# A change to a kernel

A Trainium2 kernel in Tile for eight cores. Each change is traced through the code before it is run; then its result is given, and at the end why.

## The inputs

From the reference program:

~~~python
D_MODEL = 1024
BATCH = 1
SEQ = 512
DEPTH = 2
A_HEADS = 4
A_NOPE = 64
A_ROPE = 32
A_V = 64
Q_LORA = 192
KV_LORA = 128
ROPE_THETA = 10000.0
B_HEADS = 4
B_DIM = 64
DILATED_PATTERNS = ((128, 1), (512, 4), (2048, 16))
DIL_BLOCK = 128
C_HEADS = 4
C_DIM = 64
IDX_HEADS = 8
IDX_DIM = 32
IDX_TOPK_MAX = 256
D_HEADS = 4
D_QK = 32
D_V = 64
BRANCH_WIDTH = 256
MIX_WIDTH = 4 * BRANCH_WIDTH
NUM_BUCKETS = 32
MAX_DISTANCE = 2048
BIAS_HEADS = B_HEADS + C_HEADS + D_HEADS
Q_BLOCK = 128
NEG_INF = -1e30
EPS = 1e-6
SPLIT_SIZES = (
    Q_LORA, KV_LORA, A_ROPE, BRANCH_WIDTH,
    BRANCH_WIDTH, BRANCH_WIDTH, BRANCH_WIDTH, BRANCH_WIDTH,
    BRANCH_WIDTH, BRANCH_WIDTH, BRANCH_WIDTH, IDX_HEADS * IDX_DIM, IDX_DIM, IDX_HEADS, BRANCH_WIDTH,
    2 * D_HEADS * D_QK, 2 * D_HEADS * D_QK, D_HEADS * D_V, BRANCH_WIDTH,
)
IN_COLS = sum(SPLIT_SIZES)
kernel_name = "hybrid_mla_dilated_dsa_diff_parallel_heads"
_drawn_inputs = setup_float32
def setup_float32(seed: int = 0) -> dict:
    key = jax.random.key(0)
    ks = jax.random.split(key, 12)
    nrm = jax.random.normal
    return {
        "x": nrm(ks[0], (BATCH, SEQ, D_MODEL), jnp.float32),
        "w_in": nrm(ks[1], (DEPTH, D_MODEL, IN_COLS), jnp.float32) * D_MODEL ** -0.5,
        "w_out": nrm(ks[2], (DEPTH, MIX_WIDTH, D_MODEL), jnp.float32) * MIX_WIDTH ** -0.5,
        "norm_pre": 1.0 + 0.05 * nrm(ks[3], (DEPTH, D_MODEL), jnp.float32),
        "norm_post": 1.0 + 0.05 * nrm(ks[4], (DEPTH, D_MODEL), jnp.float32),
        "mla_q_norm": 1.0 + 0.05 * nrm(ks[5], (DEPTH, Q_LORA), jnp.float32),
        "mla_kv_norm": 1.0 + 0.05 * nrm(ks[6], (DEPTH, KV_LORA), jnp.float32),
        "mla_w_uq": nrm(ks[7], (DEPTH, Q_LORA, A_HEADS * (A_NOPE + A_ROPE)), jnp.float32) * Q_LORA ** -0.5,
        "mla_w_ukv": nrm(ks[8], (DEPTH, KV_LORA, A_HEADS * (A_NOPE + A_V)), jnp.float32) * KV_LORA ** -0.5,
        "diff_lambda": 0.1 * nrm(ks[9], (DEPTH, 4, D_QK), jnp.float32),
        "diff_subln": 1.0 + 0.05 * nrm(ks[10], (DEPTH, D_V), jnp.float32),
        "rel_bias": 0.5 * nrm(ks[11], (NUM_BUCKETS, BIAS_HEADS), jnp.float32),
    }
def setup_float32(seed=0):
    import zlib
    import numpy as np
    out = dict(_drawn_inputs(seed))
    spreads = {}
    factors = {'mla_q_norm': 3.823}
    for name, (base, spread) in spreads.items():
        noise = np.random.default_rng([zlib.crc32(name.encode()), seed]).standard_normal(out[name].shape)
        drawn = base * np.exp(spread * noise) if base else spread * noise
        out[name] = jnp.asarray(drawn.astype(out[name].dtype))
    for name, factor in factors.items():
        out[name] = (out[name] * factor).astype(out[name].dtype)
    return out
def setup_inputs():
    return {k: jnp.asarray(v).astype(jnp.bfloat16) for k, v in setup_float32(0).items()}
~~~

## The kernel

This version passes the check below. Parts that the changes do not touch are left out, as marked.

~~~python
import math
import numpy as np
import ml_dtypes
from concourse import mybir
import concourse.bass as bass
ALU = mybir.AluOpType
ACT = mybir.ActivationFunctionType
AX = mybir.AxisListType.X
F32 = mybir.dt.float32
BF16 = mybir.dt.bfloat16
NEG = -1e30
EPS = 1e-6
# ... lines 13 to 24 left out
def _consts():
# ... lines 26 to 31 left out
    mult = (d <= 128).astype(np.int64) + (d % 4 == 0) + (d % 16 == 0)
    e[32] = np.where(d < 0, NEG, 0.0)
    lg = np.where(mult > 0, np.log(np.maximum(mult, 1)), NEG)
# ... lines 35 to 53 left out
    for b in range(8):
        for t, m in enumerate((co, si)):
# ... lines 56 to 78 left out
def kernel(tc, ins, outs):
# ... lines 80 to 82 left out
    RG = [list(range(8))]
# ... lines 84 to 89 left out
    with (
        tc.sbuf_pool(name="cst", bufs=1) as cst,
# ... lines 92 to 94 left out
        tc.sbuf_pool(name="rot", bufs=2) as rot,
# ... lines 96 to 101 left out
    ):
        def mm_ps():
            return pmm.tile([128, 512], F32, name="mm")
        def tp_ps():
            return ptp.tile([128, 4, 128], F32, name="tp")
        def sm_ps():
            return po.tile([128, 512], F32, name="o")
        dma = nc.sync.dma_start
        adma = nc.scalar.dma_start
        def halves(t, src):
            for c in range(2):
                dma(out=t[64 * c:64 * c + 64, :], in_=src[c])
        h_sb = cst.tile([128, 512], F32, name="h_sb")
        xb = cst.tile([128, 512], BF16, name="xb")
        small = cst.tile([128, 228], F32, name="small")
        pairf = small[:, 64:192]
        epsb = small[:, 29:30]
        eye = cst.tile([128, 384], BF16, name="eye")
        ident, flip, dup = eye[:, 0:128], eye[:, 128:256], eye[:, 256:384]
        gpre, gpost = [None, None], [None, None]
        def gain(dst, src, L, nm, q):
            a = cst.tile([128, 512], BF16, name=f"{nm}{L}")
            for c in range(2):
                q(out=a[64 * c:64 * c + 64, :], in_=src[L, 512 * c:512 * c + 512].partition_broadcast(64))
            dst[L] = a
        W1, WK4, W2, WKR, WT, WUQ, WUKV, GB, GQ, WO, WC = ([None, None] for _ in range(11))
# ... lines 128 to 170 left out
        def load_wt(L, blocks):
            if WT[L] is None:
                WT[L] = wp.tile([128, 8, 640], BF16, name="wt")
            for c0, blk in blocks:
                dma(out=WT[L][:, :, blk * 64:blk * 64 + 64], in_=wv[L][:, :, bass.ds(c0 + 64 * hd, 64)])
# ... lines 176 to 184 left out
        def prep_wu(L):
# ... lines 186 to 189 left out
            nc.gpsimd.tensor_scalar(out=GQ[L][:, 3:4], in0=GB[L][:, 3:4], scalar1=0.2 + 0.6 * math.exp(-0.3 * L), scalar2=None, op0=ALU.mult)
# ... lines 191 to 202 left out
            wo = wq.tile([128, 8, 1024], BF16, name="wo")
# ... lines 204 to 206 left out
                dma(out=wo[64:128, i:i + 1, :], in_=hdn(256)[:, i:i + 1, :])
            for i in range(2):
                dma(out=wo[:, 4 + i, :], in_=w_out[L, 768 + 128 * i:896 + 128 * i, :])
                dma(out=wo[:, 6 + i, :], in_=w_out[L, 512 + 128 * i:640 + 128 * i, :])
            WO[L] = wo
        for c in range(2):
            dma(out=xb[64 * c:64 * c + 64, :], in_=x[0, :, 512 * c:512 * c + 512])
        gain(gpre, ins["norm_pre"], 0, "gpre", nc.gpsimd.dma_start)
        adma(out=small[:], in_=csm[:, :])
        dma(out=eye[:], in_=ceye[:, :])
        load_w1(0)
        pid = nc.partition_id()
        par = pid // 4
        hd = pid % 4
        e_sb = cst.tile([35, FL + FC], BF16, name="e_sb")
        dma(out=e_sb[:, 0:FL], in_=ce[:, bass.ds(64 - 64 * par, FL)])
        dma(out=e_sb[:, FL:FL + FC], in_=ce[:, bass.ds(512 - 128 * hd - 64 * par, FC)])
        rball = cst.tile([32, 12], BF16, name="rball")
        dma(out=rball[:], in_=ins["rel_bias"][:, :])
        rb = cst.tile([35, 36], BF16, name="rb")
        load_w2(0)
        cm = cst.tile([128, 512], BF16, name="cm")
        dma(out=cm[:], in_=ccm[bass.ds(256 * hd + 128 * par, 128), :])
        rk = cst.tile([128, 2, 64], F32, name="rk")
        rq = cst.tile([128, 256], F32, name="rq")
        lamp = cst.tile([128, 2, 128], BF16, name="lamp")
        tab = cst.tile([128, 5, 512], BF16, name="tab")
        tabr = wk.tile([128, 5, 512], BF16, name="tabr")
        f_dr = dr.tile([96, 576], BF16, name="f_dr")
        ones = cst.tile([128, 128], BF16, name="ones")
        nc.vector.memset(ones[:], 1.0)
        y_send = cst.tile([128, 8, 2, 64], BF16, name="y_send")
        nc.vector.memset(y_send[:], 0.0)
# ... lines 240 to 255 stand in the diff
            nc.vector.tensor_scalar(out=e[:, 0:n], in0=e[:, 0:n], scalar1=1e30, scalar2=1.0, op0=ALU.min, op1=ALU.add)
            return e[:, 0:n]
        def sig2(ev):
            nc.scalar.activation(ev, ev, ACT.Ln)
            nc.scalar.activation(ev, ev, ACT.Exp, scale=-1.0)
        def layer(L, order):
            S = {}
            w1, w2 = W1[L], W2[L]
            own = {}
            cc_ = {}
            us = wk.tile([128, 8, 64], BF16, name="us")
            kia = wk.tile([128, 8, 64], BF16, name="kia")
            ut = wk.tile([128, 8, 8, 64], BF16, name="ut")
            xs = wk.tile([128, 7, 64], BF16, name="xs")
            xall = wk.tile([128, 7, 8, 64], BF16, name="xall")
            y_all = wk.tile([128, 8, 2, 64], BF16, name="y_all")
            ukeys = [ut[:, :, k, :].rearrange("a (p j) f -> a j p f", p=2) for k in range(8)]
# ... lines 273 to 279 stand in the diff
                for k in range(4):
                    nc.tensor.transpose(ut_ps[:, k, :], u[:, k * 128:(k + 1) * 128], ident)
                nc.vector.tensor_copy(us[:].rearrange("a (c k) f -> a k c f", c=2), ut_ps[:].rearrange("a k (c f) -> a k c f", c=2))
            def open_x():
                cx = tc.collective(replica_groups=RG, shared_outs=[kia[:], ut[:], xall[:]], sems=3)
                cc_["x"] = (cx, cx.__enter__())
            def ki():
                ip = sm_ps()
                for k in range(8):
                    nc.tensor.matmul(ip[:, 0:64], lhsT=WK4[L][:, k, :, :].rearrange("a b c -> a (b c)"), rhs=us[:, k, :], start=(k == 0), stop=(k == 7))
                kio = wk.tile([128, 64], BF16, name="kio")
                nc.vector.tensor_copy(kio[:], ip[:, 0:64])
                cx, cc = cc_["x"]
                i0 = cc.remote_dma_broadcast_einops(kia[:], kio[:], remote_sem=cc.sems[0], repeat="R p f -> S p R f")
                cc.wait_inc(cc.sems[0], i0, acquire=[kia[:]])
            def send_u():
                cx, cc = cc_["x"]
                i1 = cc.remote_dma_broadcast_einops(ut[:], us[:], remote_sem=cc.sems[1], repeat="R p k f -> S p R k f")
                cc.wait_inc(cc.sems[1], i1, acquire=[ut[:]])
            def send_x():
                cx, cc = cc_["x"]
                inc = cc.remote_dma_broadcast_einops(xall[:], xs[:], remote_sem=cc.sems[2], repeat="R p k f -> S p k R f")
                cc.wait_inc(cc.sems[2], inc, acquire=[xall[:]])
                cx.__exit__(None, None, None)
            def open_y():
                cx = tc.collective(replica_groups=RG, shared_outs=[y_all[:]], sems=1)
                cc_["y"] = (cx, cx.__enter__())
            def send_y():
                cx, cc = cc_["y"]
                inc = cc.remote_dma_broadcast_einops(y_all[:], y_send[:], remote_sem=cc.sems[0], rearrange="R p S k f -> S p R k f")
                cc.wait_inc(cc.sems[0], inc, acquire=[y_all[:]])
                cx.__exit__(None, None, None)
            def qi():
                ip = mm_ps()
# ... lines 314 to 316 left out
                own["qi"] = wk.tile([128, 2, 64], BF16, name="qi")
                nc.scalar.copy(own["qi"][:].rearrange("a b c -> a (b c)"), ip[:, 0:128])
                wi_ps = mm_ps()
# ... lines 320 to 325 left out
                nc.vector.tensor_tensor(out=aw[:], in0=wi_ps[:, 0:4], in1=s5[:], op=ALU.mult)
                dg = wk.tile([128, 4, 128], BF16, name="dg")
                for i in range(4):
                    nc.vector.tensor_scalar(out=dg[:, i, :], in0=dup, scalar1=s5[:, i:i + 1], scalar2=None, op0=ALU.mult)
                own["aw"], own["dg"] = aw, dg
            def proj_own(ps, o, m, c, w, a):
                for k in range(8):
                    nc.tensor.matmul(ps[o:o + m, c:c + 64], lhsT=w[:, k, a:a + m], rhs=us[:, k, :], start=(k == 0), stop=(k == 7))
            def oa1():
# ... lines 335 to 342 left out
            def oa2():
                ap_ = own["ap"]
                sqx = wk.tile([128, 192], BF16, name="sqx")
                nc.scalar.activation(sqx[:], ap_[:, 0:192], ACT.Square)
                own["sqx"] = sqx
            def oa2b():
                sqx = own["sqx"]
                ms = sm_ps()
                nc.tensor.matmul(ms[:, 0:64], lhsT=ones[:], rhs=sqx[:, 0:64], start=True, stop=True)
                nc.tensor.matmul(ms[:, 64:128], lhsT=ones[:], rhs=sqx[:, 64:128], start=True, stop=False)
                nc.tensor.matmul(ms[:, 64:128], lhsT=ones[0:64, :], rhs=sqx[0:64, 128:192], start=False, stop=True)
                rsx = wk.tile([128, 128], F32, name="rsx")
                nc.scalar.activation(rsx[:, 0:64], ms[:, 0:64], ACT.Ln, bias=epsb, scale=1.0 / 128)
                nc.scalar.activation(rsx[:, 64:128], ms[:, 64:128], ACT.Ln, bias=epsb, scale=1.0 / 192)
                nc.scalar.activation(rsx[:], rsx[:], ACT.Exp, scale=-0.5)
                own["rsx"] = rsx
            def oa3():
                ap_, rsx, gq = own["ap"], own["rsx"], GQ[L]
                t1 = rot.tile([128, 2, 64], F32, name="t1")
                nc.vector.tensor_tensor(out=t1[64:128], in0=ap_[64:128, 128:256].rearrange("a (b c) -> a b c", b=2), in1=rk[64:128], op=ALU.mult)
                nc.vector.scalar_tensor_tensor(out=xs[:, 0, :], in0=ap_[:, 0:64], scalar=gq[:, 2:3], in1=rsx[:, 0:64], op0=ALU.mult, op1=ALU.mult)
                nc.vector.scalar_tensor_tensor(out=xs[:, 1, :], in0=ap_[:, 64:128], scalar=gq[:, 0:1], in1=rsx[:, 64:128], op0=ALU.mult, op1=ALU.mult)
                nc.vector.scalar_tensor_tensor(out=xs[0:64, 2, :], in0=ap_[0:64, 128:192], scalar=gq[0:64, 1:2], in1=rsx[0:64, 64:128], op0=ALU.mult, op1=ALU.mult)
                nc.vector.tensor_tensor(out=xs[64:128, 2, :], in0=t1[64:128, 0, :], in1=t1[64:128, 1, :], op=ALU.add)
            def oc():
                cp = mm_ps()
                for i in range(4):
                    proj_own(cp, 0, 128, 64 * i, WC[L], 256 + 128 * i)
                own["ocp"] = cp
            def oc2():
                cp = own["ocp"]
                nc.scalar.copy(xs[:, 3:7, :].rearrange("a b c -> a (b c)"), cp[:, 0:256])
            def cq1():
                cp = mm_ps()
                for i in range(2):
                    proj_own(cp, 0, 128, 64 * i, WC[L], 128 * i)
                    proj_own(cp, 0, 128, 128 + 64 * i, WC[L], 768 + 128 * i)
                qc = wk.tile([128, 2, 64], BF16, name="qc")
                nc.scalar.mul(qc[:].rearrange("a b c -> a (b c)"), cp[:, 0:128], 0.125)
                own["qc"], own["cp"] = qc, cp
                own["sgc"] = sig1(cp[:, 128:256], 128, "sg")
            def cq2():
                sig2(own["sgc"])
                gC = wk.tile([128, 128], F32, name="gC")
                nc.vector.tensor_tensor(out=gC[:], in0=own["cp"][:, 128:256], in1=own["sgc"], op=ALU.mult)
                own["gC"] = gC
            def logits():
                kin = kia[:].rearrange("a (p j) f -> a j p f", p=2)
                rl = wk.tile([128, 4, 512], BF16, name="rl")
                for i in range(4):
                    l_ps = mm_ps()
                    for c in range(2):
                        r = 32 * ((2 * i + c) % 4)
                        nc.tensor.matmul(l_ps[64 * c:64 * c + 64, :], lhsT=own["qi"][r:r + 32, i // 2, :], rhs=kin[r:r + 32], start=True, stop=True)
                    if i % 2 == 0:
                        nc.scalar.activation(rl[:, i, :], l_ps[:], ACT.Relu, scale=own["aw"][:, i:i + 1])
                    else:
                        nc.vector.tensor_scalar(out=rl[:, i, :], in0=l_ps[:], scalar1=own["aw"][:, i:i + 1], scalar2=0.0, op0=ALU.mult, op1=ALU.max)
                own["rl"] = rl
            def score():
                sc_ps = mm_ps()
                for i in range(4):
                    nc.tensor.matmul(sc_ps[:], lhsT=own["dg"][:, i, :], rhs=own["rl"][:, i, :], start=(i == 0), stop=(i == 3))
                own["sc_ps"] = sc_ps
            T = {}
            def init1():
                sc_ps = own["sc_ps"]
                sc = wk.tile([128, 512], F32, name="sc")
                scb = wk.tile([128, 512], BF16, name="scb")
                mx = wk.tile([128, 4], F32, name="mx")
                nc.vector.tensor_tensor_reduce(out=sc[:], in0=sc_ps[:], in1=cm[:], scale=1.0, scalar=-3e38, op0=ALU.add, op1=ALU.max, accum_out=mx[:, 0:1])
                nc.scalar.copy(scb[:], sc[:])
                T.update(sc=sc, scb=scb, mx=mx)
            def init2():
                sc_ps, mx = own["sc_ps"], T["mx"]
                nc.vector.tensor_reduce(out=mx[:, 1:2], in_=sc_ps[:], axis=AX, op=ALU.min)
                nc.vector.scalar_tensor_tensor(out=mx[:, 2:3], in0=mx[:, 0:1], scalar=mx[:, 1:2], in1=small[:, 19:20], op0=ALU.subtract, op1=ALU.max)
                dk = wk.tile([128, 16], F32, name="dk")
                nc.vector.tensor_scalar(out=dk[:], in0=small[:, 0:16], scalar1=mx[:, 2:3], scalar2=None, op0=ALU.mult)
                th = rot.tile([128, 3], F32, name="th")
                nc.vector.tensor_scalar(out=th[:], in0=dk[:, 0:3], scalar1=mx[:, 1:2], scalar2=None, op0=ALU.add)
                T.update(lo=mx[:, 1:2], th=th, dk=dk)
            def rc_(i):
                th, scb, dk, lo = T["th"], T["scb"], T["dk"], T["lo"]
                ct = rot.tile([128, 3], F32, name="ct")
                ja = rot.tile([128, 512], BF16, name="ja")
                nc.scalar.activation(ja[:], scb[:], ACT.Sign, scale=-1.0, bias=th[:, 2:3], accum_out=ct[:, 2:3])
                for c in range(2):
                    jd = rot.tile([128, 512], BF16, name="jd")
                    nc.vector.tensor_scalar(out=jd[:], in0=scb[:], scalar1=th[:, c:c + 1], scalar2=None, op0=ALU.is_lt, op1=ALU.add, accum_out=ct[:, c:c + 1])
                pre = rot.tile([128, 4], F32, name="pre")
                if i < NR - 1:
                    nc.vector.tensor_scalar(out=pre[:, 0:3], in0=dk[:, 4 * i + 4:4 * i + 7], scalar1=lo, scalar2=None, op0=ALU.add)
                else:
                    nc.vector.tensor_tensor(out=pre[:, 0:1], in0=dk[:, 4 * i + 3:4 * i + 4], in1=lo, op=ALU.add)
                gg = rot.tile([128, 3], BF16, name="gg")
                nc.vector.tensor_tensor(out=gg[:], in0=ct[:], in1=small[:, 16:19], op=ALU.is_le)
                n_ps = sm_ps()
                for c in range(3):
                    nc.tensor.matmul(n_ps[:, 0:1], lhsT=dup, rhs=gg[:, c:c + 1], start=(c == 0), stop=(c == 2))
                T.update(pre=pre, n=n_ps)
            def rt_(i):
                pre, n_ps, dk, lo = T["pre"], T["n"], T["dk"], T["lo"]
                dl = dk[:, 4 * i + 3:4 * i + 4]
                th = rot.tile([128, 3], F32, name="th")
                if i < NR - 1:
                    nc.vector.scalar_tensor_tensor(out=th[:], in0=n_ps[:, 0:1].to_broadcast([128, 3]), scalar=dl, in1=pre[:, 0:3], op0=ALU.mult, op1=ALU.add)
                    lo2 = rot.tile([128, 1], F32, name="lo")
                    nc.vector.scalar_tensor_tensor(out=lo2[:], in0=n_ps[:, 0:1], scalar=dl, in1=lo, op0=ALU.mult, op1=ALU.add)
                    T["lo"] = lo2[:]
                else:
                    nc.vector.scalar_tensor_tensor(out=th[:, 0:1], in0=n_ps[:, 0:1], scalar=dl, in1=pre[:, 0:1], op0=ALU.mult, op1=ALU.add)
                T["th"] = th
            def f1():
                hb = wk.tile([128, 512], BF16, name="hb")
                gc = wk.tile([128, 1], F32, name="gc")
                nc.vector.tensor_scalar(out=hb[:], in0=T["scb"][:], scalar1=T["th"][:, 0:1], scalar2=None, op0=ALU.is_ge, op1=ALU.add, accum_out=gc[:])
                yy = wk.tile([128, 512], F32, name="yy")
                nc.vector.scalar_tensor_tensor(out=yy[:], in0=hb[:], scalar=-3e38, in1=T["sc"][:], op0=ALU.mult, op1=ALU.add)
                zz = rot.tile([128, 8], F32, name="zz")
                nc.vector.tensor_scalar(out=zz[:], in0=small[:, 20:28], scalar1=gc[:], scalar2=127.5, op0=ALU.add, op1=ALU.is_ge)
                T.update(yy=yy, zz=zz)
            def f2():
                m8 = rot.tile([128, 8], F32, name="m8")
                nc.vector.max(out=m8[:], in_=T["yy"][:])
                nc.vector.scalar_tensor_tensor(out=m8[:], in0=T["zz"][:], scalar=3.2e38, in1=m8[:], op0=ALU.mult, op1=ALU.add)
                nc.vector.match_replace(out=T["yy"][:], in_to_replace=m8[:], in_values=T["yy"][:], imm_value=-3e38)
            def f3():
                msk = wk.tile([128, 512], BF16, name="msk")
                nc.vector.tensor_scalar(out=msk[:].rearrange("a (p j f) -> a j p f", p=2, j=4), in0=T["yy"][:].rearrange("a (j p f) -> a j p f", p=2, j=4), scalar1=-2e38, scalar2=NEG, op0=ALU.is_gt, op1=ALU.mult)
                own["msk"] = msk
            k_bd = wk.tile([128, 512], BF16, name="k_bd")
            q_bd = wk.tile([128, 256], BF16, name="q_bd")
            gate = wk.tile([128, 512], F32, name="gate")
            def keys(nm, a, k0, k1):
                if k0 == 0:
                    own[nm] = mm_ps()
                for k in range(k0, k1):
                    nc.tensor.matmul(own[nm][:], lhsT=WT[L][:, k, a:a + 128], rhs=ukeys[k], start=(k == 0), stop=(k == 7))
            def kb2():
                keys("kb", 0, 4, 8)
            def kbe():
                nc.scalar.copy(k_bd[:], own["kb"][:])
            def qb():
                ps = mm_ps()
                for k in range(8):
                    nc.tensor.matmul(ps[:, 0:256], lhsT=WT[L][:, k, 256:384], rhs=utq(k), start=(k == 0), stop=(k == 7))
                nc.scalar.activation(q_bd[:], ps[:, 0:256], ACT.Identity, scale=small[:, 28:29])
            def vb2():
                keys("vb", 128, 4, 8)
                vt = wk.tile([128, 512], BF16, name="vt")
                nc.scalar.copy(vt[:], own["vb"][:])
                own["vt"] = vt
            def vb3():
                t_ps = ptp.tile([128, 4, 128], BF16, name="vtp", tag="tp")
                for j in range(4):
                    nc.tensor.transpose(t_ps[:, j, :], own["vt"][:, j * 128:(j + 1) * 128], ident)
                v = wk.tile([128, 4, 128], BF16, name="v_bd")
                nc.vector.tensor_copy(v[:], t_ps[:])
                own["v_bd"] = v
            def gt(i):
                ps = mm_ps()
                for k in range(8):
                    nc.tensor.matmul(ps[:, 0:256], lhsT=WT[L][:, k, 384 + 128 * i:512 + 128 * i], rhs=utq(k), start=(k == 0), stop=(k == 7))
                own["g", i] = ps
                own["sg", i] = sig1(ps[:, 0:256], 256, "sg")
            def gt2(i):
                sig2(own["sg", i])
                nc.vector.tensor_tensor(out=gate[:, 256 * i:256 * i + 256], in0=own["g", i][:, 0:256], in1=own["sg", i], op=ALU.mult)
            def softmax(s_ps, n, bias, l_ap, pr):
                s_sb = rot.tile([128, 512], F32, name="s_sb")
                nm = rot.tile([128, 1], F32, name="nm")
                nc.vector.tensor_tensor_reduce(out=s_sb[:, 0:n], in0=s_ps[:, 0:n], in1=bias, scale=-1.0, scalar=3e38, op0=ALU.add, op1=ALU.min, accum_out=nm[:])
                nc.scalar.activation(pr[:, 0:n], s_sb[:, 0:n], ACT.Exp, scale=-1.0, bias=nm[:], accum_out=l_ap)
            PR, LL, RR = {}, {}, {}
            def sm(b, t):
                q, k, br = {"B": (q_bd[0:64], k_bd[0:64], 1), "D": (q_bd[64:96], k_bd[64:96], 2), "E": (q_bd[96:128], k_bd[96:128], 2),
                            "A": (own.get("q_a"), own.get("k_a"), 0)}[b]
                if t == 0:
                    PR[b] = wk.tile([128, 768], BF16, name="pr" + b)
                    LL[b] = wk.tile([128, 2], F32, name="l" + b)
                    RR[b] = wk.tile([128, 2], F32, name="r" + b)
                n = 256 * (t + 1)
                s_ps = mm_ps()
                nc.tensor.matmul(s_ps[:, 0:n], lhsT=q[:, t * 128:(t + 1) * 128], rhs=k[:, 0:n], start=True, stop=True)
                softmax(s_ps, n, tab[:, br, 512 - n:512], LL[b][:, t:t + 1], PR[b][:, 256 * t:256 * t + n])
            def rec(b):
                nc.vector.reciprocal(RR[b][:], LL[b][:])
                if b == "E":
                    nc.vector.tensor_scalar(out=RR[b][:], in0=RR[b][:], scalar1=nlam[:, L:L + 1], scalar2=None, op0=ALU.mult)
            def diag(r_ap):
                d = rot.tile([128, 128], BF16, name="diag", bufs=8)
                nc.vector.tensor_scalar(out=d[:], in0=ident, scalar1=r_ap, scalar2=None, op0=ALU.mult)
                return d
            PT = {}
            own["o"] = None
            DG = {}
            def dgs(bs):
                for t in range(2):
                    for b in bs:
                        DG[b, t] = diag(RR[b][:, t:t + 1])
            def wa(bs, t):
                n = 2 * (t + 1)
                t_ps = tp_ps() if t == 0 else mm_ps()[:].rearrange("a (b c) -> a b c", b=4)
                ds_ = [DG[b, t] for b in bs]
                for j in range(n):
                    for i, b in enumerate(bs):
                        nc.tensor.matmul(t_ps[:, j, :], lhsT=PR[b][:, 256 * t + 128 * j:256 * t + 128 * j + 128], rhs=ds_[i][:], start=(i == 0), stop=(i == len(bs) - 1))
                pt = rot.tile([128, 4, 128], BF16, name="pt", bufs=4)
# ... lines 552 to 556 left out
            def wb(bs, t):
                if own["o"] is None:
                    own["o"] = pout.tile([128, 512], F32, name="ops")
# ... lines 560 to 565 left out
            def dn1():
                sqd = rot.tile([64, 256], BF16, name="sqd")
                nc.scalar.activation(sqd[:], own["o"][0:64, 256:512], ACT.Square)
                ms = mm_ps()
                nc.tensor.matmul(ms[:, 0:256], lhsT=ones[0:64, :], rhs=sqd[:], start=True, stop=True)
                rs = rot.tile([128, 256], F32, name="rs")
                nc.scalar.activation(rs[:], ms[:, 0:256], ACT.Ln, bias=epsb, scale=1.0 / 64)
                nc.scalar.activation(rs[:], rs[:], ACT.Exp, scale=-0.5)
                own["rs"] = rs
            def dn2():
                nc.vector.tensor_tensor(out=own["rs"][:], in0=own["rs"][:], in1=gate[:, 256:512], op=ALU.mult)
                nc.vector.scalar_tensor_tensor(out=y_send[:, bass.ds(4 * par, 4), 1, :], in0=own["o"][:, 256:512].rearrange("a (j f) -> a j f", j=4), scalar=GQ[L][:, 3:4], in1=own["rs"][:].rearrange("a (j f) -> a j f", j=4), op0=ALU.mult, op1=ALU.mult)
            def yab():
                nc.vector.tensor_tensor(out=y_send[:, bass.ds(4 * par, 4), 0, :], in0=own["o"][:, 0:256].rearrange("a (j f) -> a j f", j=4), in1=gate[:, 0:256].rearrange("a (j f) -> a j f", j=4), op=ALU.mult)
            def ka():
                k_a = wk.tile([128, 512], BF16, name="k_a")
                nc.gpsimd.tensor_copy(k_a[64:128, :].rearrange("a (h p x) -> a h p x", h=2, p=2), xall[64:128, 2, :, :].rearrange("a (p h b) f -> a h p (b f)", p=2, h=2))
                ps = mm_ps()
                nc.tensor.matmul(ps[0:64, :], lhsT=WUKV[L][:, 0:64], rhs=xall[:, 0, :, :].rearrange("a (p h b) f -> a h p (b f)", p=2, h=2), start=True, stop=True)
                nc.scalar.copy(k_a[0:64, :], ps[0:64, :])
                own["k_a"] = k_a
            def qa():
                q_a = wk.tile([128, 256], BF16, name="q_a")
                ps = mm_ps()
                for i, n in ((0, 128), (1, 64)):
                    nc.tensor.matmul(ps[:, 0:256], lhsT=WUQ[L][0:n, i, 0:128], rhs=xall[0:n, 1 + i, bass.ds(4 * par, 4), :], start=(i == 0), stop=(i == 1))
                nc.vector.tensor_tensor(out=q_a[64:128, :], in0=ps[64:128, 0:256], in1=rq[64:128, :], op=ALU.mult)
                nc.scalar.mul(q_a[0:64, :], ps[0:64, 0:256], 96 ** -0.5)
                own["q_a"] = q_a
            def va():
                v_a = wk.tile([128, 4, 64], BF16, name="v_a")
                ps = mm_ps()
                for j, r0 in enumerate((0, 4, 2, 6)):
                    nc.tensor.matmul(ps[:, j * 64:(j + 1) * 64], lhsT=xall[:, 0, r0:r0 + 2, :].rearrange("a b f -> a (b f)"), rhs=WUKV[L][:, 64:128], start=True, stop=True)
                nc.scalar.copy(v_a[:].rearrange("p a b -> p (a b)"), ps[:, 0:256])
                own["v_a"] = v_a
            def vc(g):
                t_ps = ptp.tile([128, 4, 128], BF16, name="vtp", tag="tp")
                for j in range(4):
                    nc.tensor.transpose(t_ps[:, j, :], xall[:, 5 + g, 2 * j:2 * j + 2, :].rearrange("a b f -> a (b f)"), ident)
# ... lines 606 to 608 left out
            def cs1(g):
                s_ps = mm_ps()
                for c in range(2):
                    nc.tensor.matmul(s_ps[64 * c:64 * c + 64, :], lhsT=own["qc"][64 * c:64 * c + 64, g, :], rhs=xall[64 * c:64 * c + 64, 3 + g, :, :], start=True, stop=False)
# ... lines 613 to 615 left out
                    own["lc"] = wk.tile([128, 4], F32, name="lc")
                    own["yC"] = wk.tile([128, 2, 64], BF16, name="yC")
                softmax(s_ps, 512, tab[:, 3 + g, :], own["lc"][:, g:g + 1], own["prC"][:, g, :])
            def cd(g):
                nc.vector.reciprocal(own["lc"][:, 2 + g:3 + g], own["lc"][:, g:g + 1])
                d = rot.tile([128, 128], BF16, name="diagc")
                nc.vector.tensor_scalar(out=d[:], in0=ident, scalar1=own["lc"][:, 2 + g:3 + g], scalar2=None, op0=ALU.mult)
                own[f"dc{g}"] = d
            def cs2(g):
                t_ps = tp_ps()
                for j in range(4):
                    nc.tensor.matmul(t_ps[:, j, :], lhsT=own["prC"][:, g, 128 * j:128 * j + 128], rhs=own[f"dc{g}"][:], start=True, stop=True)
                pt = rot.tile([128, 4, 128], BF16, name="pt", bufs=4)
                nc.vector.tensor_copy(pt[:, 0:2, :], t_ps[:, 0:2, :])
                nc.scalar.copy(pt[:, 2:4, :], t_ps[:, 2:4, :])
                PT["C", g] = pt
            def cs3(g):
                oc_ = mm_ps()
                for j in range(4):
                    for c in range(2):
                        nc.tensor.matmul(oc_[64 * c:64 * c + 64, 0:64], lhsT=own[f"vc{g}"][:, j, 64 * c:64 * c + 64], rhs=PT["C", g][:, j, 64 * c:64 * c + 64], start=(j == 0), stop=(j == 3))
                nc.vector.tensor_tensor(out=own["yC"][:, g, :], in0=oc_[:, 0:64], in1=own["gC"][:, 64 * g:64 * g + 64], op=ALU.mult)
            def outp(i0, i1):
                if i0 == 0:
                    yq = wk.tile([128, 6, 64], BF16, name="yq")
                    nc.vector.tensor_copy(yq[:, 0:4, :], y_all[:, bass.ds(4 * par, 4), 0, :])
                    for c in range(2):
                        a = slice(64 * c, 64 * c + 64)
                        cp = nc.vector.tensor_copy if c else nc.scalar.copy
                        cp(yq[a, 4:6, :], y_all[a, bass.ds(4 * par, 4), 1, :].rearrange("a (i t) f -> a t i f", t=2)[:, c])
                    own["yq"] = yq
                    own["ops"] = pout.tile([128, 512], F32, name="ops")
                for i in range(i0, i1):
# ... lines 649 to 660 stand in the diff
                    nc.vector.tensor_copy(rb[0:32, b:b + 1], rball[:, bass.ds(c0 + hd, 1)])
                nc.vector.tensor_copy(rb[0:32, 4:8], rball[:, 4:8])
            def tabf():
                f_sb = cst.tile([96, 576], BF16, name="f_sb")
                fp, fq = mm_ps(), mm_ps()
                for g, a in enumerate((192, 64, FL)):
                    w = rb[:, 4:36] if g == 2 else rb[:, 0:32]
                    nc.tensor.matmul(fp[32 * g:32 * g + 32, 0:512], lhsT=w, rhs=e_sb[:, a:a + 512], start=True, stop=True)
                    nc.tensor.matmul(fq[32 * g:32 * g + 32, 0:64], lhsT=w, rhs=e_sb[:, a + 512:a + 576], start=True, stop=True)
                nc.vector.tensor_copy(f_sb[:, 512:576], fq[0:96, 0:64])
                nc.scalar.copy(f_sb[:, 0:512], fp[0:96, 0:512])
                adma(out=f_dr[:], in_=f_sb[:])
            def gath(c):
                v = f_dr[:]
                for j in range(2):
                    if not c:
                        src = bass.AP(v.tensor, v.offset + 32 * j * 576, [[1, 64], [576, 3], [1, 512]])
                        dma(out=tabr[64 * j:64 * j + 64, 0:3, :], in_=src)
                    else:
                        src = bass.AP(v.tensor, v.offset + (64 + j) * 576, [[1, 64], [2 * 576, 2], [1, 512]])
                        dma(out=tabr[64 * j:64 * j + 64, 3:5, :], in_=src)
            def tb(b):
                fp = mm_ps()
                nc.tensor.matmul(fp[:], lhsT=flip, rhs=tabr[:, b, :], start=True, stop=True)
                if b in (1, 2):
                    nc.scalar.copy(tab[:, b, :], fp[:])
                elif b == 0:
                    for h in range(2):
                        nc.scalar.copy(tab[:, 0, 256 * h:256 * h + 256].rearrange("a (p b f) -> a b p f", p=2, b=2),
                                       fp[:, 256 * h:256 * h + 256].rearrange("a (b p f) -> a b p f", p=2, b=2))
                else:
                    nc.scalar.copy(tab[:, b, :].rearrange("a (p j f) -> a j p f", p=2, j=4), fp[:].rearrange("a (j p f) -> a j p f", p=2, j=4))
            def lam1():
                pr = rot.tile([128, 4, 32], F32, name="lpr")
                sm_ = rot.tile([128, 2, 2], F32, name="lsm")
                lv = lamp[:].rearrange("p m (a b c) -> p (m a) b c", a=2, b=2)
                nc.vector.tensor_tensor(out=pr[:], in0=lv[:, :, 0, :], in1=lv[:, :, 1, :], op=ALU.mult)
                nc.vector.tensor_reduce(out=sm_[:].rearrange("p m a -> p (m a)"), in_=pr[:], axis=AX, op=ALU.add)
                nc.scalar.activation(sm_[:], sm_[:], ACT.Exp)
                own["lsm"] = sm_
            def lam2():
                sm_ = own["lsm"]
                for M in range(2):
                    nc.vector.scalar_tensor_tensor(out=nlam[:, M:M + 1], in0=sm_[:, M, 1:2], scalar=-(0.8 - 0.6 * math.exp(-0.3 * M)), in1=sm_[:, M, 0:1], op0=ALU.add, op1=ALU.subtract)
# ... lines 705 to 713 left out
            def ld2b():
                nc.vector.memset(WT[0][:, 0, 256:258], 0.0)
# ... lines 716 to 720 left out
                gain(gpost, ins["norm_post"], 0, "gpost", dma)
# ... lines 722 to 728 left out
                gain(gpost, ins["norm_post"], 1, "gpost", dma)
            def ld3():
                load_wc(1, True)
                load_wc(1, False)
            def ld4():
# ... lines 734 to 739 left out
                nc.gpsimd.dma_start(out=lamp[:].rearrange("p a b -> p (a b)"), in_=ins["diff_lambda"][:, :, :].flatten().partition_broadcast(128))
            def pw1():
                prep_w1(0)
            def pgq():
                prep_gq(L)
            def pwu():
                prep_wu(L)
            F = dict(norm=norm, ki=ki, qi=qi, oa1=oa1, oa2=oa2, oa3=oa3, oc=oc, X=send_x, cq1=cq1, cq2=cq2, logits=logits, score=score,
                     f1=f1, f2=f2, f3=f3, kb1=lambda: keys("kb", 0, 0, 4), kb2=kb2, qb=qb, vb1=lambda: keys("vb", 128, 0, 4), vb2=vb2, vb3=vb3,
                     dn1=dn1, dn2=dn2, yab=yab, ka=ka, qa=qa, va=va, Yo=open_y, Y=send_y, post=post, tabf=tabf, lam1=lam1, lam2=lam2,
                     o6=lambda: outp(0, 6), o8=lambda: outp(6, 8), ld1=ld1, ld2=ld2, ld3=ld3, ld4=ld4, pw2=pw2, pgq=pgq, pld=pld, pw1=pw1, open=open_x, rbp=rbp, kbe=kbe, gd=lambda: gt(1), gab=lambda: gt(0), gd2=lambda: gt2(1), gab2=lambda: gt2(0), i1=init1, i2=init2, pwu=pwu, U=send_u, oa2b=oa2b, oc2=oc2, ld2b=ld2b)
            for i in range(NR):
                F[f"r{i}c"] = lambda i=i: rc_(i)
                F[f"r{i}t"] = lambda i=i: rt_(i)
            for b in "ABDE":
                F["R" + b] = lambda b=b: rec(b)
                for t in range(2):
                    F[f"{b}{t}"] = lambda b=b, t=t: sm(b, t)
            for bs in ("A", "B", "DE"):
                for t in range(2):
                    F[f"wa{bs}{t}"] = lambda bs=bs, t=t: wa(bs, t)
                    F[f"dg{bs}"] = lambda bs=bs: dgs(bs)
                    F[f"wb{bs}{t}"] = lambda bs=bs, t=t: wb(bs, t)
            for g in range(2):
                F[f"vc{g}"] = lambda g=g: vc(g)
                F[f"Cd{g}"] = lambda g=g: cd(g)
                for i, f in enumerate((cs1, cs2, cs3)):
                    F[f"C{i + 1}{g}"] = lambda g=g, f=f: f(g)
            for b in range(5):
                F[f"tb{b}"] = lambda b=b: tb(b)
            for s in order.split():
                F[s]()
        layer(0, '''
            open pw1 norm ki pld U pgq ld1 rbp qi tabf ld2 pw2 logits oa1 oa2 score oa2b oc i1 oa3 oc2 X ld2b pwu i2
# ... lines 774 to 807 stand in the diff
~~~

## The check

Each version is built for the chip and then run in the instruction-level simulator with its race detector on. The run must end, and the outputs must be finite and agree with the reference within bounds. A version can fail by a data race, a semaphore race, a deadlock, NaN or inf, wrong values, a read of memory that it has not written, or a refusal by the build. The simulator fills memory that was never written with NaN and refuses most reads of bytes that still belong to an earlier tile. Tile gives a tile its slot at its first write; tiles of one tag take their slots in the order in which the code first writes them, while other ready work may be reordered; a deadlock over slots is found when the kernel is built. The race detector takes semaphore waits and drains, with what follows from them, as order. Queue order serves between TensorE's matmuls and transposes, except in the row-tile case below; on another engine it does not order a compute instruction's write after an earlier compute instruction's read, whatever the distance. It also counts as data races, when nothing orders them, two engines on one PSUM bank and 32-partition quadrant, reads included; two matmuls from different row tiles of one tiling mode into one bank and quadrant; and two Pool instructions in which different Q7 cores both read or both write the same 16 partitions, the cores being counted from each operand's start partition. A wait on an engine's compute instruction covers its earlier compute instructions. Most reads of SBUF or PSUM bytes last written under another tensor's name are refused, padding included.

## Change 1, to the kernel above

~~~diff
--- before.py
+++ after.py
@@ -240,16 +240,17 @@
         load_gq(0, nc.gpsimd.dma_start)
         nc.gpsimd.tensor_copy(h_sb[:], xb[:])
         nlam = cst.tile([128, 2], F32, name="nlam")
-        yn = [None]
-        def row_rstd(src, n):
-            jk = rot.tile([128, 512], BF16, name="jk")
-            st = rot.tile([128, 3], F32, name="st")
-            nc.scalar.activation(jk[:], src, ACT.Square, accum_out=st[:, 0:1])
+        st4 = cst.tile([128, 4], F32, name="st4")
+        nxt = {}
+        def pair_sum(a, b):
             ps = sm_ps()
-            nc.tensor.matmul(ps[:, 0:1], lhsT=pairf, rhs=st[:, 0:1], start=True, stop=True)
-            nc.scalar.activation(st[:, 1:2], ps[:, 0:1], ACT.Ln, bias=epsb, scale=1.0 / n)
-            nc.scalar.activation(st[:, 2:3], st[:, 1:2], ACT.Exp, scale=-0.5)
-            return st[:, 2:3]
+            nc.tensor.matmul(ps[:, 0:b - a], lhsT=pairf, rhs=st4[:, a:b], start=True, stop=True)
+            return ps
+        def rstd(src, nm):
+            st = rot.tile([128, 2], F32, name=nm)
+            nc.scalar.activation(st[:, 0:1], src, ACT.Ln, bias=epsb, scale=1.0 / 1024)
+            nc.scalar.activation(st[:, 1:2], st[:, 0:1], ACT.Exp, scale=-0.5)
+            return st[:, 1:2]
         def sig1(ps_ap, n, name):
             e = rot.tile([128, 512], F32, name=name)
             nc.scalar.activation(e[:, 0:n], ps_ap, ACT.Exp, scale=-1.0)
@@ -273,7 +274,11 @@
             utq = lambda k: ut[:, bass.ds(4 * par, 4), k, :]
             def norm():
                 hv = xb if L == 0 else h_sb
-                rs0 = row_rstd(hv[:], 1024)
+                if L == 0:
+                    jk = rot.tile([128, 512], BF16, name="jk")
+                    nc.scalar.activation(jk[:], xb[:], ACT.Square, accum_out=st4[:, 3:4])
+                    nxt["rs"] = rstd(pair_sum(3, 4)[:, 0:1], "st0")
+                rs0 = nxt["rs"]
                 u = wk.tile([128, 512], BF16, name="u")
                 nc.vector.scalar_tensor_tensor(out=u[:], in0=hv[:], scalar=rs0, in1=gpre[L][:], op0=ALU.mult, op1=ALU.mult)
                 ut_ps = ptp.tile([128, 4, 128], BF16, name="utp", tag="tp")
@@ -649,12 +654,27 @@
                     for c in range(2):
                         nc.tensor.matmul(own["ops"][64 * c:64 * c + 64, :], lhsT=own["yq"][:, i, :] if i < 6 else own["yC"][:, i - 6, :], rhs=WO[L][:, i, 512 * c:512 * c + 512], start=(i == 0), stop=(i == 7))
             def post():
-                rs2 = row_rstd(own["ops"][:], 1024)
-                y = wk.tile([128, 512], F32, name="yn")
-                nc.vector.scalar_tensor_tensor(out=y[:], in0=own["ops"][:], scalar=rs2, in1=gpost[L][:], op0=ALU.mult, op1=ALU.mult)
-                if L == 0:
-                    nc.vector.tensor_tensor(out=h_sb[:], in0=h_sb[:], in1=y[:], op=ALU.add)
-                yn[0] = y
+                ops = own["ops"]
+                jk = rot.tile([128, 512], BF16, name="jk")
+                nc.scalar.activation(jk[:], ops[:], ACT.Square, accum_out=st4[:, 0:1])
+                z = wk.tile([128, 512], F32, name="z")
+                nc.vector.tensor_tensor(out=z[:], in0=ops[:], in1=gpost[L][:], op=ALU.mult)
+                ps = pair_sum(0, 1)
+                if L == 1:
+                    nxt.update(z=z, a=rstd(ps[:, 0:1], "st1"))
+                    return
+                a_ = rstd(ps[:, 0:1], "st1")
+                jz = rot.tile([128, 512], BF16, name="jk")
+                nc.scalar.activation(jz[:], z[:], ACT.Square, accum_out=st4[:, 1:2])
+                hz = wk.tile([128, 512], F32, name="yy")
+                nc.vector.tensor_tensor_reduce(out=hz[:], in0=h_sb[:], in1=z[:], scale=2.0, scalar=0.0, op0=ALU.mult, op1=ALU.add, accum_out=st4[:, 2:3])
+                p2 = pair_sum(1, 4)
+                sq = rot.tile([128, 4], F32, name="sq")
+                nc.vector.tensor_copy(sq[:, 0:3], p2[:, 0:3])
+                nc.vector.scalar_tensor_tensor(out=sq[:, 3:4], in0=sq[:, 0:1], scalar=a_, in1=sq[:, 1:2], op0=ALU.mult, op1=ALU.add)
+                nc.vector.scalar_tensor_tensor(out=sq[:, 3:4], in0=sq[:, 3:4], scalar=a_, in1=sq[:, 2:3], op0=ALU.mult, op1=ALU.add)
+                nc.vector.scalar_tensor_tensor(out=h_sb[:], in0=z[:], scalar=a_, in1=h_sb[:], op0=ALU.mult, op1=ALU.add)
+                nxt["rs"] = rstd(sq[:, 3:4], "st0")
             def rbp():
                 nc.vector.tensor_copy(rb[:], small[0:35, 192:228])
                 for b, c0 in ((1, 0), (2, 8)):
@@ -774,34 +794,33 @@
             r0c kb1 r0t lam1
             r1c kb2 r1t lam2
             r2c kbe r2t
-            r3c ka r3t tb2 qa va f1 Yo qb tb1 D0 D1 f2 E0 E1 tb0 f3 vb1 vb2 B0 B1 vc0 vb3 A0 A1 RD RE dgDE waDE0 waDE1 RB dgB gd wbDE0 wbDE1 waB0 waB1 vc1 RA dgA dn1 gab
-            wbB0 wbB1 gd2 waA0 waA1 gab2 wbA0 wbA1 dn2 yab Y
-            ld3 tb3 tb4 cq1 cq2 C10 C11 o6 Cd0 Cd1 C20 C21 C30 C31 o8 post
+            r3c ka r3t tb2 qa va f1 Yo qb tb1 D0 D1 f2 E0 E1 tb0 f3 vb1 vb2 B0 B1 vc0 vb3 A0 A1 RD RE dgDE waDE0 waDE1 RB dgB gd wbDE0 wbDE1 tb3 waB0 waB1 vc1 cq1 RA dgA dn1 gab tb4
+            wbB0 wbB1 gd2 waA0 waA1 cq2 gab2 wbA0 wbA1 dn2 yab Y
+            ld3 C10 C11 o6 Cd0 Cd1 C20 C21 C30 C31 o8 post
         ''')
         prep_w1(1)
         prep_w2(1)
         prep_gq(1)
         prep_wu(1)
         layer(1, '''
-            open norm ki U ld4 qi oa1 oa2 oa2b oc oa3 oc2 X cq1 logits kb1 cq2 score kb2 kbe i1 qb i2
-            r0c vb1 r0t
-            r1c D0 D1 vb2 r1t
-            r2c E0 E1 vb3 r2t
-            r3c B0 B1 ka qa va RD RE r3t dgDE waDE0 f1 Yo A0 waDE1 A1 RB dgB gd f2 wbDE0 wbDE1 waB0 waB1 dn1 gab RA dgA wbB0 wbB1 gd2 waA0 gab2 vc0 waA1 wbA0 wbA1 dn2 yab Y
-            f3 C10 C11 vc1 o6 Cd0 Cd1 C20 C21 C30 C31 o8 post
+            open norm ki U ld4 qi logits oa1 score oa2 oa2b oc i1 oa3 oc2 X i2
+            r0c kb1 r0t
+            r1c kb2 r1t
+            r2c kbe qb r2t
+            r3c D0 D1 vb1 r3t ka f1 Yo vb2 E0 E1 qa va f2 vb3 B0 B1 f3 A0 A1 RD RE dgDE waDE0 waDE1 RB dgB gd wbDE0 wbDE1 waB0 waB1 cq1 vc0 vc1 RA dgA dn1 gab
+            wbB0 wbB1 gd2 cq2 waA0 waA1 gab2 wbA0 wbA1 dn2 yab Y
+            C10 C11 o6 Cd0 Cd1 C20 C21 C30 C31 o8 post
         ''')
-        yn = yn[0]
+        hall = [wk.tile([128, 8, 256], BF16, name=f"hall{q}", tag="ut" if q else "xall") for q in range(2)]
+        with tc.collective(replica_groups=RG, shared_outs=[hall[0][:], hall[1][:]], sems=2) as cc:
+            for q in range(2):
+                cs = slice(256 * q, 256 * q + 256)
+                ho = wk.tile([128, 256], BF16, name=f"ho{q}")
+                nc.vector.scalar_tensor_tensor(out=ho[:], in0=nxt["z"][:, cs], scalar=nxt["a"], in1=h_sb[:, cs], op0=ALU.mult, op1=ALU.add)
+                inc = cc.remote_dma_broadcast_einops(hall[q][:], ho[:], remote_sem=cc.sems[q], repeat="R p f -> S p R f")
+                cc.wait_inc(cc.sems[q], inc, acquire=[hall[q][:]])
         for q in range(2):
-            cs = slice(256 * q, 256 * q + 256)
-            ho = wk.tile([128, 256], BF16, name=f"ho{q}")
-            nc.vector.tensor_tensor(out=ho[:], in0=h_sb[:, cs], in1=yn[:, cs], op=ALU.add)
-            hall = wk.tile([128, 8, 256], BF16, name=f"hall{q}", tag="ut" if q else "xall")
-            with tc.collective(replica_groups=RG, shared_outs=[hall[:]], sems=1) as cc:
-                (recv,) = cc.sems
-                inc = cc.remote_dma_broadcast_einops(hall[:], ho[:], remote_sem=recv, repeat="R p f -> S p R f")
-                cc.wait_inc(recv, inc, acquire=[hall[:]])
-            for p in range(2):
-                for c in range(2):
-                    eng = nc.sync if p == 0 else nc.scalar
-                    o0 = 512 * c + 256 * q
-                    eng.dma_start(out=out[0, :, :].rearrange("(j p r) d -> p r j d", p=2, r=64)[p][:, :, o0:o0 + 256], in_=hall[64 * c:64 * c + 64, 4 * p:4 * p + 4, :])
+            for i, eng in enumerate(((nc.sync, nc.scalar, nc.gpsimd, nc.sync), (nc.gpsimd, nc.scalar, nc.sync, nc.scalar))[q]):
+                p, c = i // 2, i % 2
+                o0 = 512 * c + 256 * q
+                eng.dma_start(out=out[0, :, :].rearrange("(j p r) d -> p r j d", p=2, r=64)[p][:, :, o0:o0 + 256], in_=hall[q][64 * c:64 * c + 64, 4 * p:4 * p + 4, :])
~~~

### Trace

1. The hunks in order.
   - Setup: `row_rstd` gives way to `st4` ([128,4] fp32, pool `cst`), the dict `nxt`, `pair_sum` (tag `o`, PSUM) and `rstd` (rot tags `st0`, `st1`).
   - `norm`: the sum of squares is formed only for L=0, into `st4[:,3:4]`; L=1 takes `nxt["rs"]`.
   - `post`: `z` replaces `yn`; adds `jk` twice, `hz` (tag `yy`), `sq`, and columns 0 to 2 of `st4`.
   - Layer 0 order: `tb3`, `tb4`, `cq1`, `cq2` move before `Y`.
   - Layer 1 order: `logits` to `B1`, `cq1`, `cq2`, `vc0`, `vc1`, `f3` and others move.
   - Tail: one collective with two semaphores for both `hall` tiles; output DMAs on three queues.

2. `st4` bytes. Column 3 is written by `nc.scalar.activation(jk[:], xb[:], ACT.Square, accum_out=st4[:, 3:4])` in layer 0. `pair_sum(3, 4)` reads only that column. In `post`, column 0 comes from the Square of `ops` and is read by `pair_sum(0, 1)`. Column 1 comes from the Square of `z`, column 2 from `tensor_tensor_reduce`. `pair_sum(1, 4)` reads columns 1, 2, 3: all written, under the name `st4`. ScalarE and VectorE write different columns, and the matmul is ordered after both by tile tracking. Layer 1 writes column 0 again, after its reader in layer 0.

3. Does the algebra hold? `h_sb` is a copy of `xb`, so column 3 pairs to Σh². With a = `a_`, Σ(h+az)² = a²Σz² + 2aΣhz + Σh². The code forms `sq3 = sq0*a + sq1`, with sq0 = Σz² and sq1 = Σ2hz (`scale=2.0`), then `sq3*a + sq2`, with sq2 = Σh². The terms match. `pairf` sums the two partition halves of each row, as before, and the result is scaled by 1/1024. `h_sb` is updated with the same `a_`. The sum is a square norm, so the Ln has a positive input apart from rounding that is tiny beside Σh².

4. Does `z` times `a` equal the old `y`? The old line was (ops·rs2)·gpost; the new one is ops·gpost, scaled by `a` later. `a` comes from Σops², not Σz², so the value is equal. In layer 1 the function returns early, and the tail does `z*a + h_sb`.

5. Lifetimes. `st0` is made twice (layer 0 `norm`, layer 0 `post`) with rot's two slots, and the second is read in layer 1 `norm`. `st1` is made twice; the second lives to the tail. `hz` uses tag `yy`: layer 0's `yy` ends at `f3`, and layer 1's `f1` writes after `hz`, which nobody reads. `ps` is read only by the Ln that yields `a_`, which precedes p2's need, so even a single `o` slot would serve.

6. Operands in `post`. ScalarE's Square and VectorE's multiply both read the `ops` bank. The Trainium skill says that two reads of a bank by different engines collide too. Tile serialises same-bank pairs of two engines within a tensor, so the two reads get an order. `hz` has both inputs in SBUF at partition 0; the scalar `a_` is a [128,1] column. `p2` is read by VectorE into SBUF as fp32.

7. Does `sg` run out? In layer 0: `gd` takes one `sg`, `cq1` the second, and `gab` is the third, while `gd2`, which ends the first, stands later in the text. The tag is in `rot` with `bufs=2`. So `gab`'s first Exp waits for the release of `gd`'s tile. `gd2` needs `own["sg", 1]`, `own["g", 1]` and `gate[:,256:512]`; none depends on `gab`, on `tb4` or on `wbB0`. Its Ln, Exp and multiply are ready work that can be placed ahead of the stalled Exp. Then `gab` gets the slot, and `gab2` follows. Layer 1 has the same pattern (`gd`, `cq1`, `gab`, then `gd2`). First-write order in the tag is gd, cq1, gab, so no cycle arises.

8. And `mm` over the same stretch? `gd`, `cq1` and `gab` hold a bank each; `dn1`, `tb4` and `waA1` ask for short ones. The size of `pmm` stands in left-out lines. The releasers `gd2`, `cq2` and `gab2` allocate nothing, and each waits only on its own bank and `sg`. `dn1`, asked before `gab`, is released by its own Ln. Thus a waiting allocation always has a releaser that does not depend on it.

9. Sources of the moved layer 0 pieces. `cq1` reads `us` and `WC[0]`; `us` is written in `norm`. The loads of `WC[0]` are in left-out lines, but the only loading step that used to stand between the new and the old place is `ld3`, printed in full: it loads `WC[1]`. The same holds for `tabr[:,3:5]`, read by `tb3` and `tb4`: no `gath` call is in `ld3`. `gC` is read only in `cs3`, later.

10. Layer 1 order. `logits` needs `qi`, `aw` and `kia`: `ki` and `qi` precede it. `score` precedes `i1`, and `i2` precedes `r0c`. `kb1 kb2 kbe qb` precede `D0`. `vb1 vb2 vb3` precede `wbDE0`. `ka qa` precede `A0`; `va` precedes `wbA0`; `RB dgB` and `RA dgA` precede their `wa`. `f3` precedes `C10`; `cq1` precedes `C10` and `cq2` precedes `C30`. Diagonals: 4 + 2 + 2 = 8, equal to `bufs=8`. `X` closes its collective before `Yo`.

11. Tail. Each `hall` is 8·256·2 = 4096 bytes, in `xall` (7168) and `ut` (8192) slots, whose last readers are in layer 1. One collective with several outputs and one semaphore per send is the form of `open_x`. q=0 increments and waits on `sems[0]`, q=1 on `sems[1]`, so no wait is met by another's count. `nxt["z"]`, `nxt["a"]` and `h_sb` are all written. For i = 0, 1, 2, 3, (p,c) = (0,0), (0,1), (1,0), (1,1); with q = 0, 1 this covers eight disjoint output blocks. GpSimd issues plain copies from SBUF to DRAM, legal for that queue.

12. Weighing. No step ended in a fault. The riskiest new access is the third live `sg` tile written by `gab`; it closes because `sig2(own["sg", i])` in `gd2` depends on nothing of `gab`. The remaining uncertainty is slot behaviour in the unprinted pool sizes. The forecast is that the version builds, runs to its end and agrees with the reference.

Verdict before the run: it passes the check (chance of passing: 84 in 100).

### Result

The version deadlocked.

~~~text
concourse.bass_interp.DeadlockException: Deadlock detected!
Tile sg_882 (needed by I-883, InstActivation from kernel.py::256) is waiting for a slot of tag 'sg' (without tag= or offset=, a tile's tag is its name) of pool 'rot' (bufs=2); all of that tag's slots are held by sg_785, sg_858.
Tile mm_902 (needed by I-903, InstMatmult from kernel.py::555) is waiting for a slot of tag 'mm' (without tag= or offset=, a tile's tag is its name) of pool 'pmm' (bufs=4); all of that tag's slots are held by mm_776, mm_823, mm_873, mm_885.
Tile wo_1096 (needed by I-1097, InstDMACopy from kernel.py::206) is waiting for a slot of tag 'wo' (without tag= or offset=, a tile's tag is its name) of pool 'wq' (bufs=1); all of that tag's slots are held by wo_451.
If the tiles on a line above must be live at the same time, raise bufs= for their tag or give some of them another tag.
Core 0, ins I-884, InstTensorScalarPtr from kernel.py::257 deadlocked waiting for instruction I-883, InstActivation from kernel.py::256 to complete in instruction I-884
Core 0, ins I-887, InstTensorCopy from kernel.py::712 deadlocked waiting for instruction I-883, InstActivation from kernel.py::256 to start in instruction I-887
Core 0, ins I-894, InstActivation from kernel.py::260 deadlocked waiting for instruction I-887, InstTensorCopy from kernel.py::712 to start in instruction I-894
Core 0, ins I-895, InstActivation from kernel.py::261 deadlocked waiting for instruction I-894, InstActivation from kernel.py::260 to complete in instruction I-895
Core 0, ins I-896, InstTensorTensor from kernel.py::516 deadlocked waiting for instruction I-895, InstActivation from kernel.py::261 to complete in instruction I-896
Core 0, ins I-896, InstTensorTensor from kernel.py::516 deadlocked waiting for instruction I-884, InstTensorScalarPtr from kernel.py::257 to start in instruction I-896
[cut]
~~~

## Trying a fix

Slots of `sg` in `rot` (bufs=2): `sg_785` is `gd`'s and `sg_858` is `cq1`'s. `sg_882`, `gab`'s, is the third before any `sig2`. `gab`'s Exp, I-883, waits for a slot. I-887, `tb4`'s copy, waits for I-883 to start, and I-894, the Ln of `gd2`, waits for I-887. So I-896, the multiply that frees `sg_785`, stays behind the stalled Exp. `mm_902` (`waA1`) follows: `mm_776`, `mm_823`, `mm_873`, `mm_885` are those of `gd`, `cq1`, `gab`, `tb4`. `wo_1096` likely waits for the unreached `o8`. The list is cut. The change put `cq1` between `gd` and `gab` in both layers. A repair can end one `sg` before the third is written. `gd2` needs nothing from `gab`, so moving it ahead costs no space, unlike a third slot.

~~~diff
--- before.py
+++ after.py
@@ -795,6 +795,6 @@
             r1c kb2 r1t lam2
             r2c kbe r2t
-            r3c ka r3t tb2 qa va f1 Yo qb tb1 D0 D1 f2 E0 E1 tb0 f3 vb1 vb2 B0 B1 vc0 vb3 A0 A1 RD RE dgDE waDE0 waDE1 RB dgB gd wbDE0 wbDE1 tb3 waB0 waB1 vc1 cq1 RA dgA dn1 gab tb4
-            wbB0 wbB1 gd2 waA0 waA1 cq2 gab2 wbA0 wbA1 dn2 yab Y
+            r3c ka r3t tb2 qa va f1 Yo qb tb1 D0 D1 f2 E0 E1 tb0 f3 vb1 vb2 B0 B1 vc0 vb3 A0 A1 RD RE dgDE waDE0 waDE1 RB dgB gd wbDE0 wbDE1 tb3 waB0 waB1 vc1 cq1 RA dgA dn1 gd2 gab tb4
+            wbB0 wbB1 waA0 waA1 cq2 gab2 wbA0 wbA1 dn2 yab Y
             ld3 C10 C11 o6 Cd0 Cd1 C20 C21 C30 C31 o8 post
         ''')
@@ -808,6 +808,6 @@
             r1c kb2 r1t
             r2c kbe qb r2t
-            r3c D0 D1 vb1 r3t ka f1 Yo vb2 E0 E1 qa va f2 vb3 B0 B1 f3 A0 A1 RD RE dgDE waDE0 waDE1 RB dgB gd wbDE0 wbDE1 waB0 waB1 cq1 vc0 vc1 RA dgA dn1 gab
-            wbB0 wbB1 gd2 cq2 waA0 waA1 gab2 wbA0 wbA1 dn2 yab Y
+            r3c D0 D1 vb1 r3t ka f1 Yo vb2 E0 E1 qa va f2 vb3 B0 B1 f3 A0 A1 RD RE dgDE waDE0 waDE1 RB dgB gd wbDE0 wbDE1 waB0 waB1 cq1 vc0 vc1 RA dgA dn1 gd2 gab
+            wbB0 wbB1 cq2 waA0 waA1 gab2 wbA0 wbA1 dn2 yab Y
             C10 C11 o6 Cd0 Cd1 C20 C21 C30 C31 o8 post
         ''')
~~~

At most two `sg` tiles are then live in either layer: `gd` with `cq1`, then `cq1` with `gab`. `mm` stays within four, since the bank of `gd` is freed before `gab` asks. No tile is added, and `gate` is written earlier but still before `dn2`. What remains is a fault that the deadlock hid, in the tail's joint collective or in the rewritten `post`; reading shows none, so a pass is likely. Chance of passing: 86 in 100.

The patched version passed the check.

The patched version passed the check; it was not run on a chip. The run confirms that ending `gd`'s tile before `gab` writes its own closes the deadlock. The patch cures the fault in layer 0 and keeps the change's stages. It gives up only the place of `gd2` behind `gab`, `wbB0` and `wbB1`, and in layer 0 behind `tb4`. The same move in layer 1 mends the other printed place, but no run tested either line alone.

## Why change 1 failed

What decides the case is that the ScalarE instructions named in the message start in the order in which they were written. Where an engine's instructions start in the order in which they were written, and the instructions that free a slot are written behind the one that waits for it, on the same engine, they cannot run first, so the tiles of one tag alive up to that point in written order must stay within the slots. The message is where this order shows. Before the change no more than two `sg` tiles were alive at once: layer 0 ran `cq1` and `cq2` after `Y`, and layer 1 had finished both before `gd`.

On a chip. The build stops while the instructions are being ordered, so no program exists and nothing reaches a chip.

The trace in hindsight. Step 7 went wrong. It counted the three tiles and two slots correctly, then closed with "Its Ln, Exp and multiply are ready work that can be placed ahead of the stalled Exp." That reordering was assumed. Permission to reorder ready work is no promise that a later-written instruction passes a stalled one on its own engine. The printed order string already placed `gab` before `gd2` and `cq2`, with `bufs=2` on `rot` and one name, `"sg"`, in both `gt` and `cq1`.

Step 8 repeats the assumption: "a waiting allocation always has a releaser that does not depend on it" is false, since `gd2`, whose multiply is the last reader of `gd`'s `sg` and `mm` tiles, stood behind `gab`. Its words that `gd2`, `cq2` and `gab2` "allocate nothing" are false as well: `cq2` makes `gC`, and `gate` gets its slot at its first write, which is in `gd2`. The message lists neither tile as waiting. Step 12 rests on step 7.

Step 7's remark that layer 1 has the same pattern is right, and the patched version moves `gd2` there too. The message concerns layer 0, for only that order has `tb4`.

To carry over. When a change reorders stages that share a pool tag, count the tiles alive in written order against `bufs`. Where the count exceeds it, do not close the question by assuming that a later-written releaser on the same engine will overtake the instruction waiting for the slot.
